# A change to a kernel

A Trainium2 kernel in raw Bass for eight cores. Each change is traced through the code before it is run; then its result is given, and at the end why.

## The inputs

From the reference program:

~~~python
D_MODEL = 1024
BATCH = 8
SEQ = 2048
DEPTH = 2
DEC_BATCH = 128
DEC_SEQ = 4
PAST_LEN = 16384
HEAD_DIM = 64
N_HEADS = D_MODEL // 128
N_KV_HEADS = 2
Q_GROUP = N_HEADS // N_KV_HEADS
WINDOW = 128
ATTN_WIDTH = N_HEADS * HEAD_DIM
KV_WIDTH = N_KV_HEADS * HEAD_DIM
SSM_WIDTH = D_MODEL // 2
GROUP_CH = 16
SSM_GROUPS = SSM_WIDTH // GROUP_CH
SSM_STATE = 64
D_FF = 4 * D_MODEL
IN_COLS = ATTN_WIDTH + 2 * KV_WIDTH + SSM_WIDTH + 2 * D_MODEL
EPS = 1e-6
DT_MIN = 0.001
DT_MAX = 0.1
NEG_INF = -1e30
def setup_inputs(seed: int = 0) -> dict:
    key = jax.random.key(seed)
    ks = jax.random.split(key, 32)
    f32 = jnp.float32
    nrm = lambda k, shape, s: jax.random.normal(k, shape, f32) * s
    rows = min(WINDOW, PAST_LEN)
    L, G, P, GC = DEPTH, SSM_GROUPS, SSM_STATE, GROUP_CH
    n_idx = jnp.arange(P, dtype=f32)
    return {
        'x_prompt': nrm(ks[0], (BATCH, SEQ, D_MODEL), 1.0),
        'x_sample': nrm(ks[1], (DEC_BATCH, DEC_SEQ, D_MODEL), 1.0),
        'cache_k': nrm(ks[2], (L, DEC_BATCH, rows, N_KV_HEADS, HEAD_DIM), 1.0),
        'cache_v': nrm(ks[3], (L, DEC_BATCH, rows, N_KV_HEADS, HEAD_DIM), 1.0),
        'state_ssm_re': nrm(ks[4], (L, DEC_BATCH, G, P), 0.5),
        'state_ssm_im': nrm(ks[5], (L, DEC_BATCH, G, P), 0.5),
        'norm1_g': 1.0 + nrm(ks[6], (L, D_MODEL), 0.02),
        'w_in': nrm(ks[7], (L, D_MODEL, IN_COLS), D_MODEL ** -0.5),
        'b_gate': nrm(ks[8], (L, 2 * D_MODEL), 0.01),
        'q_norm_g': 1.0 + nrm(ks[9], (L, HEAD_DIM), 0.02),
        'k_norm_g': 1.0 + nrm(ks[10], (L, HEAD_DIM), 0.02),
        'attn_sinks': nrm(ks[11], (L, N_HEADS), 0.5),
        'lam_re': -0.5 + nrm(ks[12], (L, G, P), 0.01),
        'lam_im': math.pi * n_idx + nrm(ks[13], (L, G, P), 0.01),
        'log_step': jax.random.uniform(ks[14], (L, G), f32, math.log(DT_MIN), math.log(DT_MAX)),
        'b_re': nrm(ks[15], (L, G, P, GC), (2 * GC) ** -0.5),
        'b_im': nrm(ks[16], (L, G, P, GC), (2 * GC) ** -0.5),
        'c_re': nrm(ks[17], (L, G, GC, P), P ** -0.5),
        'c_im': nrm(ks[18], (L, G, GC, P), P ** -0.5),
        'd_skip': nrm(ks[19], (L, SSM_WIDTH), 1.0),
        'w_glu': nrm(ks[20], (L, SSM_WIDTH, SSM_WIDTH), SSM_WIDTH ** -0.5),
        'b_glu': nrm(ks[21], (L, SSM_WIDTH), 0.01),
        'w_attn_o': nrm(ks[22], (L, ATTN_WIDTH, D_MODEL), ATTN_WIDTH ** -0.5),
        'w_ssm_o': nrm(ks[23], (L, SSM_WIDTH, D_MODEL), SSM_WIDTH ** -0.5),
        'w_out': nrm(ks[24], (L, D_MODEL, D_MODEL), D_MODEL ** -0.5),
        'norm2_g': 1.0 + nrm(ks[25], (L, D_MODEL), 0.02),
        'w_up': nrm(ks[26], (L, D_MODEL, D_FF), D_MODEL ** -0.5),
        'w_down': nrm(ks[27], (L, D_FF, D_MODEL), D_FF ** -0.5),
    }
~~~

## The kernel

This version passes the check below. Parts that the changes do not touch are left out, as marked.

~~~python
import math
import numpy as np
from contextlib import ExitStack
import concourse.bass as bass
import concourse.mybir as mybir
from concourse.bass_utils import run_bass_kernel_spmd
F32 = mybir.dt.float32
BF16 = mybir.dt.bfloat16
I32 = mybir.dt.int32
AF = mybir.ActivationFunctionType
ALU = mybir.AluOpType
NCORES = 8
D = 1024
T = 2048
NS = 64
NT = T + NS
L = 2
EPS = 1e-6
HEAD_PERM = [0, 4, 1, 5, 2, 6, 3, 7]
TWO_PI = 2.0 * math.pi
FENCED = 5
RING = 3
GELU_SCALE = 1.5957691216057308
P_G1, P_G2, P_BG, P_QKG, P_ESK, P_ESX, P_DSK, P_BGL, P_END = 0, 16, 32, 64, 68, 76, 84, 116, 124
A_CHUNKS = [("u", 8, 512), ("kv", 8, 256), ("q", 8, 512), ("ga0", 8, 512), ("ga1", 8, 512), ("ao", 4, 1024),
            ("glu", 4, 512), ("gs0", 8, 512), ("so", 4, 1024), ("gs1", 8, 512), ("out0", 8, 512), ("out1", 8, 512)]
A_COLS = sum(k * n for _, k, n in A_CHUNKS)
A_OFF = {}
_o = 0
for _n, _k, _c in A_CHUNKS:
    A_OFF[_n] = _o
    _o += _k * _c
class Count:
    def __init__(self):
        self.v = {}
    def up(self, name, n=1):
        self.v[name] = self.v.get(name, 0) + n
        return self.v[name]
    def at(self, name):
        return self.v.get(name, 0)
class Waiter:
    def __init__(self, engine):
        self.engine = engine
        self.had = {}
    def wait_ge(self, sem, value):
        if value > self.had.get(id(sem), 0):
            self.had[id(sem)] = value
            self.engine.wait_ge(sem, value)
def bc_mid(ap2, n):
    return ap2.unsqueeze(1).to_broadcast([ap2.shape[0], n, ap2.shape[1]])
def bc_last(ap2, n):
    return ap2.unsqueeze(2).to_broadcast([ap2.shape[0], ap2.shape[1], n])
def subs_of(b):
    return [(0, 512)] if b < 3 else [(0, 256), (256, 320)]
def width_of(b):
    return 512 if b < 3 else 576
FSUBS = [(0, 0, 512), (1, 512, 512), (2, 1024, 512), (3, 1536, 288), (3, 1824, 288)]
FUNITS = [(c, s) for c in range(8) for s in range(5)]
def qk_units(b):
    ns = len(subs_of(b))
    return [("k", 0, si) for si in range(ns)] + [("q", i, si) for i in range(4) for si in range(ns)]
def block_items(b):
# ... lines 63 to 75 left out
    if b == 3:
        yield ("sav", 0, 0)
    for kind in ("ga", "ao"):
        for i in range(8):
            for si in range(ns):
# ... lines 81 to 84 left out
    for i in range(4):
        for si in range(ns):
            yield ("glu", i, si)
    if b < 3:
        yield ("ss", 2, 0)
        yield ("ss", 3, 0)
    for i in range(8):
        for kind in ("gs", "so"):
            for si in range(ns):
                yield (kind, i, si)
# ... lines 95 to 97 left out
def ffn_items():
    yield ("n2", 0, 0)
    for x in range(len(FUNITS) + 1):
        if x < len(FUNITS):
            for j in range(4):
                yield ("up", x, j)
            if x < 3:
                yield ("n2", x + 1, 0)
        if x >= 1:
            for m in range(8):
                yield ("dn", x - 1, m)
def make_plan():
    num, loads, last = {}, [], []
    count = 0
    def uses(kind, i):
        if kind in ("u", "q", "ao", "glu", "so"):
            return kind
        if kind in ("k", "v", "vs"):
            return "kv"
        if kind in ("ga", "gs", "out"):
            return kind + str(i // 4)
        return None
    for l in range(L):
# ... lines 121 to 123 left out
        for b in range(4):
            mine = {}
            for name, k, n in A_CHUNKS:
                mine[name] = len(loads)
                loads.append(("a", l, b, name, k, n))
                last.append(0)
                if name == "q" and b == 3:
                    mine["cache"] = len(loads)
                    loads.append(("cache", l, b, name, 1, 4096))
# ... lines 133 to 145 left out
        for kind, x, j in ffn_items():
# ... lines 147 to 153 left out
NUM, LOADS, LAST = make_plan()
def build_program():
    nc = bass.Bass("TRN2", target_bir_lowering=False)
    def din(name, shape, dt=F32):
        return nc.dram_tensor(name, list(shape), dt, kind="ExternalInput").ap()
    def dout(name, shape, dt=F32):
        return nc.dram_tensor(name, list(shape), dt, kind="ExternalOutput").ap()
    xt = din("xt", [128, 8, NT])
    cache_k = din("cache_k", [L, 16, 128, 128])
    cache_v = din("cache_v", [L, 16, 128, 128])
    cache_kv = din("cache_kv", [L, 128, 4096])
    st_in = din("st_in", [L, 128, 512])
    wa = din("wa", [L, 128, A_COLS])
    wf = din("wf", [L, 128, 8 * 8192])
    c_par = din("c_par", [128, P_END])
    tab_p = din("tab_p", [L, 128, 48])
    tab_b = din("tab_b", [L, 128, 1024])
    tab_c = din("tab_c", [L, 128, 1024])
    c_ident = din("c_ident", [128, 128])
    c_blk64 = din("c_blk64", [128, 128])
    c_biasp = din("c_biasp", [128, 2048])
    c_biasc = din("c_biasc", [128, 32])
    c_biasnf = din("c_biasnf", [64, 512])
    yt = dout("yt", [128, 8, NT])
    kp = dout("kp", [L, 128, 128])
    vp = dout("vp", [L, 128, 128])
    hp = dout("hp", [L, 128, 32])
    ksn = dout("ksn", [L, 128, 64])
    vsn = dout("vsn", [L, 64, 128])
    kso = dout("kso", [L, 16, 124, 128])
    vso = dout("vso", [L, 16, 124, 128])
    hs = dout("hs", [L, 128, 512])
    stack = ExitStack()
    with stack:
        def sb(name, shape, dt=F32):
            return stack.enter_context(nc.sbuf_tensor(name, list(shape), dt))
        def sem(name):
            return stack.enter_context(nc.semaphore(name))
        PSUM = stack.enter_context(nc.psum_tensor("PS", [128, 8, 512], F32))
        X = sb("X", [128, 8, NT])
        WR = [sb("wr%d" % i, [128, 4096], BF16) for i in range(RING)]
        BM = sb("BM", [128, 2, 16, 128], BF16)
        CM = sb("CM", [128, 2, 16, 128], BF16)
        TM = sb("TM", [128, 16, 128], BF16)
        PH = sb("PH", [128, 2, 16, 128], BF16)
        MAGT = sb("MAGT", [128, 16, 128])
        EB = sb("EB", [128, 8, 256], BF16)
# ... lines 201 to 207 left out
        H = sb("H", [128, 2, 16, 130], BF16)
        GE = sb("GE", [128, 2, 16])
        HC = sb("HC", [128, 2, 16])
        HM = sb("HM", [128, 2, 16])
        HT = sb("HT", [128, 2, 16])
        TS = sb("TS", [128, 26, 16])
        TKI = sb("TKI", [128, 32], I32)
        XN = sb("XN", [128, 8, 576], BF16)
        SQ = [sb("SQ%d" % i, [128, 2, 576], BF16) for i in range(2)]
        RS = sb("RS", [128, 576])
        def scope(prefix, shapes):
            st = ExitStack()
            out = {}
            for name, (shape, dt) in shapes.items():
                out[name] = st.enter_context(nc.sbuf_tensor(prefix + name, list(shape), dt))
            return st, out
        sc, A1 = scope("a_", dict(
            UY=([128, 4, 576], BF16), R2=([128, 4, 576], BF16), KT=([128, 128 + 576], BF16), VTO=([128, 5, 2, 128], BF16),
            VS=([64, 128], BF16), UP=([128, 16, 144], BF16), SQh0=([128, 512], BF16), SQh1=([128, 512], BF16),
            RSq0=([128, 512], F32), RSq1=([128, 512], F32)))
        sc2, A2 = scope("a_", dict(
            GA=([128, 8, 576], BF16), PT=([128, 2, 1024], BF16), Xc0=([128, 2, 512], BF16), Xc1=([128, 2, 512], BF16),
# ... lines 230 to 249 left out
        SG = [rb[0][:, 0:512], rb[0][:, 512:1024]]
        TX = [rb[1][:, 0:512], rb[1][:, 512:1024]]
        KF = PT[:, :, :].rearrange("p a b -> p (a b)")[:, 0:1152].bitcast(F32)
        VF = Y1[0][:, :].bitcast(F32)
        Pc = PT[:, 0, 0:512]
        Pn = PT[0:64, 0, 512:1024]
        DR = PT[:, 1, 0:512].bitcast(F32)
        sq_flat = [SQ[i][:, :, :].rearrange("p a b -> p (a b)")[:, 0:1024].bitcast(F32) for i in range(2)]
        H0 = sq_flat[0].rearrange("p (c n) -> p c n", c=2)
        HS = sq_flat[1].rearrange("p (c n) -> p c n", c=2)
# ... lines 260 to 264 left out
        PQ = UP[:, :, :].rearrange("p s j -> p (s j)")[:, 0:2048].bitcast(F32).rearrange("p (t s j) -> p t s j", t=2, s=16)
# ... lines 266 to 280 left out
        pool_up = sem("pool_up")
        w_in = [sem("w_in%d" % i) for i in range(RING)]
        mm_done = sem("mm_done")
        sq_done = sem("sq_done")
# ... lines 285 to 328 left out
        hp_out = sem("hp_out")
        ga_out = sem("ga_out")
        mixa_done = sem("mixa_done")
        glu_sig = sem("glu_sig")
        st_done = sem("st_done")
        gs_out = sem("gs_out")
        mixs_done = sem("mixs_done")
        mix_done = sem("mix_done")
        res_done = sem("res_done")
        carried = sem("carried")
        relu_done = sem("relu_done")
        hf_done = sem("hf_done")
        acc_done = sem("acc_done")
        shift_out = sem("shift_out")
        y_out = sem("y_out")
        def fence(e, n):
            e.drain().then_inc(fence_in, 1)
            e.wait_ge(fence_in, FENCED * n.up("fence"))
        def by_phase(ap2, lo, m):
            return ap2[:, 128 * lo:128 * (lo + m)].rearrange("p (d t c) -> p d t c", d=m, t=4)
        def p_col(o, l, n, i):
            return par[:, o + l * n + i:o + l * n + i + 1]
        tab_mark = {}
        def sp_program(sp):
            n, w = Count(), Waiter(sp)
            sp.dma_start(out=par[:], in_=c_par[:, :]).then_inc(par_in, 16)
            sp.dma_start(out=ident[:], in_=c_ident[:, :]).then_inc(par_in, 16)
            for b in range(4):
                c0, wd = b * 512, width_of(b)
                sp.dma_start(out=X[:, :, c0:c0 + wd], in_=xt[:, :, c0:c0 + wd]).then_inc(x_in[b], 16)
                if b == 0:
                    sp.dma_start(out=P0["biasp"][:], in_=c_biasp[:, :]).then_inc(bias_in, 16)
                    sp.dma_start(out=P0["biasc"][:], in_=c_biasc[:, :]).then_inc(bias_in, 16)
                    sp.dma_start(out=P0["biasnf"][:], in_=c_biasnf[:, :]).then_inc(bias_in, 16)
            fence(sp, n)
            for l in range(L):
                sp.dma_start(out=TS[:, 0:3, :], in_=tab_p[l].rearrange("p (a s) -> p a s", a=3)).then_inc(tab_in, 16)
                sp.dma_start(out=TB["Bi"][:], in_=tab_b[l].rearrange("p (c n) -> p c n", c=2)).then_inc(tab_in, 16)
                sp.dma_start(out=TB["Ci"][:], in_=tab_c[l].rearrange("p (c n) -> p c n", c=2)).then_inc(tab_in, 16)
                w.wait_ge(ph_step, tab_mark["ph", l])
                for b in range(4):
                    g = 4 * l + b
                    ns = len(subs_of(b))
                    w.wait_ge(u_out, n.up("u", 4 * ns))
                    for i in range(4):
                        for d in range(4):
                            sp.dma_start(out=UP[32 * d:32 * d + 32, i::4, 0:128],
                                         in_=UY[32 * i:32 * i + 32, :, 128 * d:128 * d + 128]).then_inc(up_in, 16)
                            if b == 3:
                                sp.dma_start(out=UP[32 * d:32 * d + 32, i::4, 128:144],
                                             in_=UY[32 * i:32 * i + 32, :, 512 + 16 * d:528 + 16 * d]).then_inc(up_in, 16)
                    if b == 3:
                        w.wait_ge(kf_done, 2 * (l + 1))
                        sp.dma_start(out=kp[l], in_=KF[:, 384:512]).then_inc(kf_out, 16)
                        sp.dma_start(out=ksn[l], in_=KF[:, 512:576]).then_inc(kf_out, 16)
                        w.wait_ge(vf_done, 2 * (l + 1))
                        sp.dma_start(out=vp[l], in_=VF[:, 0:128]).then_inc(vf_out, 16)
                        sp.dma_start(out=vsn[l], in_=VF[0:64, 128:256]).then_inc(vf_out, 16)
                        sp.dma_start(out=H0, in_=st_in[l].rearrange("p (c n) -> p c n", c=2)).then_inc(st_got, 16)
                    w.wait_ge(yg_done, n.up("yg", 5 if b == 3 else 4))
                    for i in range(4):
                        for d in range(4):
                            sp.dma_start(out=UY[32 * i:32 * i + 32, :, 128 * d:128 * d + 128],
                                         in_=UP[32 * d:32 * d + 32, i::4, 0:128]).then_inc(yg_in, 16)
                            if b == 3:
                                sp.dma_start(out=UY[32 * i:32 * i + 32, :, 512 + 16 * d:528 + 16 * d],
                                             in_=UP[32 * d:32 * d + 32, i::4, 128:144]).then_inc(yg_in, 16)
                    if b == 3:
                        w.wait_ge(hs_step, 8 * (l + 1))
                        sp.dma_start(out=hs[l], in_=sq_flat[1]).then_inc(hs_out, 16)
                        w.wait_ge(hc_step, tab_mark["hc", l])
                        sp.dma_start(out=hp[l].rearrange("p (c s) -> p c s", c=2), in_=HC[:, :, :]).then_inc(hp_out, 16)
                        w.wait_ge(hs_out, 16 * (l + 1))
                        w.wait_ge(hp_out, 16 * (l + 1))
                fence(sp, n)
                sp.dma_start(out=kso[l], in_=cache_k[l][:, 4:128, :]).then_inc(shift_out, 16)
                sp.dma_start(out=vso[l], in_=cache_v[l][:, 4:128, :]).then_inc(shift_out, 16)
                if l < L - 1:
                    fence(sp, n)
            for s, (blk, o, wd) in enumerate(FSUBS):
                sp.wait_ge(acc_done, 8 * (len(FUNITS) * L - 5 + s + 1))
                sp.dma_start(out=yt[:, :, o:o + wd], in_=X[:, :, o:o + wd]).then_inc(y_out, 16)
            sp.wait_ge(y_out, 16 * 5)
            sp.wait_ge(shift_out, 32 * L)
            sp.wait_ge(kf_out, 32 * L)
            sp.wait_ge(vf_out, 32 * L)
            sp.wait_ge(hs_out, 16 * L)
            sp.wait_ge(hp_out, 16 * L)
        def pe_program(pe):
            n, w = Count(), Waiter(pe)
            occ = {}
            def claim(bank):
                if bank in occ:
                    w.wait_ge(*occ[bank])
            def take():
                li = n.up("load") - 1
                w.wait_ge(w_in[li % RING], 16 * (li // RING + 1))
                return WR[li % RING]
            def group(out, pairs):
                m = len(pairs) - 1
                for i, (lh, rh) in enumerate(pairs):
                    mm = pe.matmul(out, lhsT=lh, rhs=rh, start=(i == 0), stop=(i == m))
                mm.then_inc(mm_done, 1)
                n.up("mm")
            def square_sums(piece, subs):
                w.wait_ge(sq_done, n.up("sq"))
                for si, (o, wd) in enumerate(subs):
                    if piece == 0:
                        claim(6 + si)
                    for k in range(2):
                        mm = pe.matmul(PSUM[:, 6 + si, 0:wd], lhsT=oned[:, :], rhs=SQ[piece % 2][:, k, o:o + wd],
                                       start=(piece == 0 and k == 0), stop=(piece == 3 and k == 1))
                mm.then_inc(mm_done, 1)
                n.up("mm")
# ... lines 443 to 464 left out
            def ssm_x(b, gi):
                if gi == 0:
                    w.wait_ge(up_in, n.up("up", 256 * (2 if b == 3 else 1)))
                claim(6)
                claim(7)
                for i in range(4):
                    s = 4 * gi + i
                    pe.matmul(PSUM[:, 6, i * 128:(i + 1) * 128], lhsT=BM[:, 0, s, :], rhs=UP[:, s, 0:128], start=True, stop=True)
                    mm = pe.matmul(PSUM[:, 7, i * 128:(i + 1) * 128], lhsT=BM[:, 1, s, :], rhs=UP[:, s, 0:128], start=True, stop=True)
                mm.then_inc(x_done, 1)
                occ[6] = occ[7] = (xev_done, n.up("xev"))
            def ssm_y(gi):
                bank = 6 + gi % 2
                w.wait_ge(h_done, n.up("h"))
                claim(bank)
                for i in range(4):
                    s = 4 * gi + i
                    out = PSUM[:, bank, i * 128:(i + 1) * 128]
                    pe.matmul(out, lhsT=TM[:, s, :], rhs=UP[:, s, 0:128], start=True, stop=False)
                    pe.matmul(out, lhsT=CM[:, 0, s, :], rhs=H[:, 0, s, 1:129], start=False, stop=False)
                    mm = pe.matmul(out, lhsT=CM[:, 1, s, :], rhs=H[:, 1, s, 1:129], start=False, stop=True)
                mm.then_inc(y_done, 1)
                occ[bank] = (y1_done, n.up("y1"))
            def ssm_sample():
                claim(6)
                for s in range(16):
                    for c in range(2):
                        mm = pe.matmul(PSUM[:, 6, 256 * c + 16 * s:256 * c + 16 * s + 16], lhsT=BM[:, c, s, :], rhs=UP[:, s, 128:144],
                                       start=(s == 0 and c == 0), stop=(s == 15 and c == 1))
                mm.then_inc(xs_done, 1)
                w.wait_ge(h0b_done, n.up("h0b"))
# ... lines 496 to 504 left out
            def scores(b, h, qk_base):
                i, rows = h // 2, slice(64 * (h % 2), 64 * (h % 2) + 64)
                ns = len(subs_of(b))
                w.wait_ge(qk_done, qk_base + ns * (i + 2))
# ... lines 509 to 518 left out
            def values(h):
                hp_ = h % 2
                bank = 4 + hp_
                w.wait_ge(eb_done, n.up("eb"))
                w.wait_ge(v_out, n.at("v"))
                claim(bank)
                out, Pt = PSUM[:, bank, :], PT[:, hp_, :].rearrange("p (t c) -> p t c", t=4)
                for t in (0, 2, 1):
                    pe.matmul(out[:, 128 * t:128 * t + 256], lhsT=VTO[:, 1 + t, hp_, :], rhs=Pt[:, t, :], start=(t == 0), stop=False)
                pe.matmul(out[:, 384:512], lhsT=VTO[:, 4, hp_, :], rhs=Pt[:, 3, 0:128], start=False, stop=False)
                pe.matmul(out[:, 0:128], lhsT=VTO[:, 0, hp_, :], rhs=Pt[:, 3, 128:256], start=False, stop=True).then_inc(pv_done, 1)
                occ[bank] = (at_done, n.up("at"))
            def attn_sample(l):
                CKV = take()
                CKT = CKV[:, 0:2048].rearrange("p (s j) -> p s j", s=16)
                CV = CKV[:, 2048:4096].rearrange("p (s j) -> p s j", s=16)
                claim(2)
                claim(3)
                for kv in range(2):
                    rows = slice(kv * 64, (kv + 1) * 64)
                    for sl in range(16):
                        pe.matmul(PSUM[:, 2 + kv, sl:256:16], lhsT=CKT[rows, sl, :], rhs=R2[rows, :, 512 + sl:576:16],
                                  start=True, stop=True)
                    mm = pe.matmul(PSUM[0:64, 2 + kv, 256:512], lhsT=KT[rows, 128 + 512:128 + 576], rhs=R2[rows, :, 512:576],
                                   start=True, stop=True)
                mm.then_inc(sc_done, 1)
# ... lines 545 to 547 left out
                for bank, use_ones in ((4, False), (5, True)):
                    for kv in range(2):
                        rows = slice(kv * 64, (kv + 1) * 64)
                        lh = ones[0:64, 0:64] if use_ones else VS[0:64, rows]
                        pe.matmul(PSUM[rows, bank, 0:256], lhsT=lh, rhs=Pn[:, kv * 256:(kv + 1) * 256], start=True, stop=False)
                        for sl in range(16):
                            lh2 = ones[:, 0:64] if use_ones else CV[:, sl, rows]
                            mm = pe.matmul(PSUM[rows, bank, sl:256:16], lhsT=lh2, rhs=Pc[:, kv * 256 + sl:kv * 256 + 256:16],
                                           start=False, stop=(sl == 15))
                mm.then_inc(mm_done, 1)
# ... lines 558 to 560 left out
            def block(l, b):
# ... lines 562 to 573 left out
                def stat(x):
                    o, wd = subs[units[x][2]]
                    bank = 2 + x % 2
                    w.wait_ge(sqh_done, n.up("sqh"))
                    claim(bank)
                    group(PSUM[:, bank, 0:wd], [(blk64[:, :], SQh[x % 2][:, 0:wd])])
                    occ[bank] = (rsq_ln, n.up("rsq"))
                for x, (kind, i, si) in enumerate(units):
                    o, wd = subs[si]
                    bank = (4, 5, 0, 1)[x % 4]
                    if kind == "k" and Wkv is None:
                        Wkv = take()[:, 0:2048].rearrange("p (k n) -> p k n", k=8)
                    if kind == "q" and Wq is None:
                        Wq = take()[:, :].rearrange("p (k n) -> p k n", k=8)
                    claim(bank)
# ... lines 589 to 591 left out
                    if x:
                        stat(x - 1)
                    if x == 3 * ns - 1 and b > 0:
                        ssm_x(b, 0)
                bank = (4, 5, 0, 1)[len(units) % 4]
# ... lines 597 to 625 left out
                def dense(pairs, wd, name, sm):
                    bank = d[0] % 6
                    d[0] += 1
                    claim(bank)
                    group(PSUM[:, bank, 0:wd], pairs)
                    occ[bank] = (sm, n.up(name))
# ... lines 632 to 688 left out
            def ffn(l):
                Hf = [B["H0"], B["H1"]]
                def x2(blk, k, o, wd):
                    return XN[:, k, 0:512] if blk == 0 else B["XN2"][:, k, o - 512:o - 512 + wd]
                def norm2(blk):
                    for piece in range(4):
                        square_sums(piece, subs_of(blk))
                W = {}
# ... lines 697 to 737 left out
        def act_program(act):
            n, w = Count(), Waiter(act)
            def copy(out, in_):
                return act.activation(out=out, in_=in_, func=AF.Copy)
            def sq_piece(number, blk, piece):
                c0, wd = 512 * blk, width_of(blk)
                w.wait_ge(mm_done, n.at("sums%d" % (piece % 2)))
                act.activation(out=SQ[piece % 2][:, :, 0:wd], in_=X[:, 2 * piece:2 * piece + 2, c0:c0 + wd], func=AF.Square).then_inc(sq_done, 1)
                n.v["sums%d" % (piece % 2)] = number
            def rs(num3, subs):
                w.wait_ge(mm_done, num3)
                w.wait_ge(xn_done, 8 * n.at("norms"))
                for si, (o, wd) in enumerate(subs):
                    act.activation(out=RS[:, o:o + wd], in_=PSUM[:, 6 + si, 0:wd], func=AF.Ln, bias=EPS).then_inc(rs_ln, 1)
                for si, (o, wd) in enumerate(subs):
                    w.wait_ge(rs_ln, n.up("rs_ln"))
                    act.activation(out=RS[:, o:o + wd], in_=RS[:, o:o + wd], func=AF.Exp, scale=-0.5).then_inc(rs_done, 1)
                n.up("norms")
            def tables_first(l):
                w.wait_ge(tab_in, 48 * (l + 1))
                act.activation(out=TS[:, 2, :], in_=TS[:, 2, :], func=AF.Exp).then_inc(tab_act, 1)
            def tables_trig(l):
                w.wait_ge(tab_step, tab_mark["T1", l])
                act.activation(out=TS[:, 3, :], in_=TS[:, 4, :], func=AF.Exp).then_inc(tab_act, 1)
                w.wait_ge(tab_step, tab_mark["ANG", l])
                act.activation(out=TS[:, 10:12, :], in_=TS[:, 6:8, :], func=AF.Sin).then_inc(tab_act, 1)
            def tables_bm(l):
                for c in range(2):
                    for gi in range(4):
                        x = n.up("bx")
                        w.wait_ge(bx_turned, x)
                        copy(BM[:, c, 4 * gi:4 * gi + 4, :], PSUM[:, 7 - (4 * c + gi) % 2, :].rearrange("p (s j) -> p s j", s=4)).then_inc(bm_out, 1)
            def block(l, b):
# ... lines 771 to 773 left out
                if b > 0:
                    w.wait_ge(st_done, n.at("glu"))
                for i in range(4):
                    for si, (o, wd) in enumerate(subs):
# ... lines 778 to 783 left out
                def square(x):
                    kind, i, si = units[x]
                    o, wd = subs[si]
                    w.wait_ge(mm_done, num(kind, i, si))
                    if x >= 2:
                        w.wait_ge(mm_done, num("st", x - 2))
                    act.activation(out=SQh[x % 2][:, 0:wd], in_=PSUM[:, (4, 5, 0, 1)[x % 4], 0:wd], func=AF.Square).then_inc(sqh_done, 1)
                def root(x):
                    o, wd = subs[units[x][2]]
                    w.wait_ge(mm_done, num("st", x))
                    i = n.up("rsq")
                    if x >= 2:
                        w.wait_ge(qk_done, i - 2)
                    elif b > 0:
                        w.wait_ge(mix_done, n.at("mix"))
                    act.activation(out=RSq[x % 2][:, 0:wd], in_=PSUM[:, 2 + x % 2, 0:wd], func=AF.Ln, bias=EPS).then_inc(rsq_ln, 1)
                    w.wait_ge(rsq_ln, i)
                    act.activation(out=RSq[x % 2][:, 0:wd], in_=RSq[x % 2][:, 0:wd], func=AF.Exp, scale=-0.5).then_inc(rsq_done, 1)
                def states(gi):
                    w.wait_ge(x_done, n.up("x"))
                    if gi >= 2:
                        w.wait_ge(h_done, 4 * g + gi - 1)
                    elif g > 0:
                        w.wait_ge(h_done, 4 * g)
                    copy(Xc[gi % 2][:, :, :], PSUM[:, 6:8, :]).then_inc(xev_done, 1)
# ... lines 809 to 836 left out
                def exps(h):
                    w.wait_ge(s_done, n.up("s"))
                    if h >= 2:
                        w.wait_ge(pv_done, 8 * g + h - 1)
                    elif g > 0:
                        w.wait_ge(pv_done, 8 * g)
                    if b == 3 and h == 0:
                        w.wait_ge(kf_out, 32 * (l + 1))
                        w.wait_ge(qk_done, n.at("rsq"))
                    act.activation(out=PT[:, h % 2, :], in_=PSUM[:, 2:4, :].rearrange("p a c -> p (a c)"), func=AF.Exp).then_inc(exp_done, 1)
                def denominators(i):
                    w.wait_ge(pv_done, 8 * g + 2 * i + 2)
                    if i >= 2:
                        w.wait_ge(at_done, 8 * g + 2 * (i - 1))
                    else:
                        w.wait_ge(qk_done, n.at("rsq"))
                    LD = RSq[i % 2]
                    c = P_ESX + 4 * l + i
                    act.activation(out=LD[0:64, :], in_=PSUM[64:128, 4, :], func=AF.Ln, bias=par[64:128, c:c + 1])
                    act.activation(out=LD[64:128, :], in_=PSUM[0:64, 5, :], func=AF.Ln, bias=par[0:64, c:c + 1]).then_inc(den_ln, 1)
                    w.wait_ge(den_ln, n.up("den"))
                    act.activation(out=LD[:, :], in_=LD[:, :], func=AF.Exp, scale=-1.0).then_inc(den_done, 1)
# ... lines 859 to 870 left out
                def gelu(wd):
                    i = n.up("gel")
                    w.wait_ge(gel_step, 3 * i)
                    T = T1[(i - 1) % 2]
                    act.activation(out=T[:, 0:wd], in_=T[:, 0:wd], func=AF.Sigmoid, scale=GELU_SCALE).then_inc(gelu_sig, 1)
# ... lines 876 to 899 left out
                for i in range(4):
                    for si, (o, wd) in enumerate(subs):
                        x = n.up("glu")
                        w.wait_ge(mm_done, num("glu", i, si))
                        if x - base > 2:
                            w.wait_ge(st_done, x - 2)
# ... lines 906 to 914 left out
                for i in range(8):
                    for si, (o, wd) in enumerate(subs):
# ... lines 917 to 920 left out
                        else:
                            w.wait_ge(st_done, n.at("glu"))
                        act.activation(out=SG[x % 2][:, 0:wd], in_=PSUM[:, d % 6, 0:wd], func=AF.Sigmoid,
                                       bias=p_col(P_BG, l, 16, 8 + i)).then_inc(gs_out, 1)
# ... lines 925 to 930 left out
                def squares(blk, lo):
                    for piece in (lo, lo + 1):
                        sq_piece(NUM[l, 9, "n2", blk, piece], blk, piece)
# ... lines 934 to 974 left out
        def dve_program(dve):
            n, w = Count(), Waiter(dve)
            def tt(out, a, b, o):
                return dve.tensor_tensor(out=out, in0=a, in1=b, op=o)
            def stt(out, a, s, b, o0, o1):
                return dve.scalar_tensor_tensor(out=out, in0=a, scalar=s, in1=b, op0=o0, op1=o1)
            def norm(dst, blk, gcol):
                c0, wd = 512 * blk, width_of(blk)
                w.wait_ge(rs_done, n.up("rs", len(subs_of(blk))))
                for k in range(8):
                    stt(dst(k), X[:, k, c0:c0 + wd], par[:, gcol + k:gcol + k + 1], RS[:, 0:wd], ALU.mult, ALU.mult).then_inc(xn_done, 1)
            def then(inst, mark=None):
                x = n.up("tab")
                inst.then_inc(tab_step, 1)
                if mark is not None:
                    tab_mark[mark] = x
                dve.wait_ge(tab_step, x)
            def T_(out, a, b, o, mark=None):
                then(tt(out, a, b, o), mark)
            def S_(out, a, s1, o1, mark=None):
                then(dve.tensor_scalar(out=out, in0=a, scalar1=s1, scalar2=None, op0=o1), mark)
            def C_(out, a, mark=None):
                then(dve.tensor_copy(out=out, in_=a), mark)
            LR, LI, LS, MG, T1_, T2_ = (TS[:, i, :] for i in (0, 1, 2, 3, 4, 5))
            ANG = TS[:, 6:8, :]
            KFt = TS[:, 8:10, :]
            SN, CS = TS[:, 10, :], TS[:, 11, :]
            CR, CI, T3_ = TS[:, 12, :], TS[:, 13, :], TS[:, 14, :]
            AP = {(c, k): TS[:, 15 + 2 * (k - 1) + c, :] for k in range(1, 5) for c in range(2)}
            MAG4, P4c, P4s = TS[:, 23, :], TS[:, 24, :], TS[:, 25, :]
            M1 = TS[:, 12:14, :]
            KI = TKI[:, :].rearrange("p (a s) -> p a s", a=2)
# ... lines 1007 to 1055 left out
            def sv(ap2):
                return ap2.rearrange("p (s c) -> p s c", s=16)
# ... lines 1058 to 1063 left out
                def cmul(outr, outi, ar, ai, br, bi, mark=None):
                    T_(q1, ar, br, ALU.mult)
                    T_(q2, ai, bi, ALU.mult)
                    T_(outr, q1, q2, ALU.subtract)
                    T_(q1, ar, bi, ALU.mult)
                    T_(q2, ai, br, ALU.mult)
                    T_(outi, q1, q2, ALU.add, mark)
# ... lines 1071 to 1091 left out
            def tables_t(l):
                w.wait_ge(k_lag, l + 1)
                kl = PSUM[:, 7, :].rearrange("p (s c) -> p s c", s=16)
                for d0 in range(4):
                    for k in range(4 - d0):
                        d1 = d0 + k
                        q_ = 3 - k
                        C_(TM[32 * d0:32 * d0 + 32, :, 32 * d1:32 * d1 + 32], kl[32 * q_:32 * q_ + 32, :, :],
                           ("TM", l) if (d0, k) == (3, 0) else None)
# ... lines 1101 to 1116 left out
            def ph(c, gi):
                return PH[:, c, 4 * gi:4 * gi + 4, :].rearrange("p s j -> p (s j)")
# ... lines 1119 to 1171 left out
            def gelu_head(l, gi, sample=False):
                i = n.up("gelu")
                Y, T = Y1[(i - 1) % 2], T1[(i - 1) % 2]
# ... lines 1175 to 1198 left out
            def gelu_tail(gi, sample=False):
                i = n.up("gelt")
                Y, T = Y1[(i - 1) % 2], T1[(i - 1) % 2]
                w.wait_ge(gelu_sig, i)
                if sample:
                    tt(UP[:, :, 128:144], Y[:, 0:256].rearrange("p (s j) -> p s j", s=16), T[:, 0:256].rearrange("p (s j) -> p s j", s=16),
                       ALU.mult).then_inc(yg_done, 1)
                else:
                    tt(UP[:, 4 * gi:4 * gi + 4, 0:128], Y[:, :].rearrange("p (s j) -> p s j", s=4), T[:, :].rearrange("p (s j) -> p s j", s=4),
                       ALU.mult).then_inc(yg_done, 1)
# ... lines 1209 to 1231 left out
            def block(l, b):
# ... lines 1233 to 1251 left out
                def mask(h):
                    w.wait_ge(exp_done, 8 * g + h + 1)
                    pv = PT[:, h % 2, :].rearrange("p (t c) -> p t c", t=4)
                    tt(pv, pv, bc_mid(EB[:, h, :], 4), ALU.mult).then_inc(eb_done, 1)
                def attn(i):
                    w.wait_ge(den_done, 4 * g + i + 1)
                    tt(R2[0:64, i, 0:512], PSUM[0:64, 4, :], RSq[i % 2][0:64, :], ALU.mult).then_inc(at_done, 1)
                    tt(R2[64:128, i, 0:512], PSUM[64:128, 5, :], RSq[i % 2][64:128, :], ALU.mult).then_inc(at_done, 1)
                for h in range(8):
                    mask(h)
                    if h < 6:
                        step(1)
                    elif h == 6:
                        step(2)
                    else:
                        step(2)
                    if h >= 2 and h % 2 == 0:
                        attn(h // 2 - 1)
                attn(3)
# ... lines 1271 to 1299 left out
                def mixa(i):
                    for si, (o, wd) in enumerate(subs):
                        w.wait_ge(mm_done, num("ao", i, si))
                        tt(GA[:, i, o:o + wd], GA[:, i, o:o + wd], PSUM[:, d[0] % 6, 0:wd], ALU.mult).then_inc(mixa_done, 1)
                        d[0] += 1
# ... lines 1305 to 1323 left out
                for i in range(4):
                    for si, (o, wd) in enumerate(subs):
                        x = n.up("glu")
                        w.wait_ge(glu_sig, x)
                        nd, lo = (4, 0) if b < 3 else (2, 2 * si)
# ... lines 1329 to 1333 left out
                for i in range(8):
                    d += ns
                    for si, (o, wd) in enumerate(subs):
                        x = n.up("gs")
                        w.wait_ge(gs_out, x)
                        w.wait_ge(mm_done, num("so", i, si))
                        if x > 2:
                            w.wait_ge(mix_done, x - 2)
# ... lines 1342 to 1352 left out
            def ffn(l):
                def norm2(blk):
                    c0, wd = 512 * blk, width_of(blk)
                    dst = (lambda k: XN[:, k, 0:512]) if blk == 0 else (lambda k: B["XN2"][:, k, c0 - 512:c0 - 512 + wd])
                    norm(dst, blk, P_G2 + 8 * l)
                norm2(0)
                norm2(1)
                for x, (c, s) in enumerate(FUNITS):
                    blk, o, wd = FSUBS[s]
                    if c == 0 and s < 2:
                        norm2(s + 2)
                    for m in range(8):
# ... lines 1365 to 1384 left out
                w.wait_ge(ph_step, tab_mark["ph", l])
                for b in range(4):
                    block(l, b)
                fence(dve, n)
                ffn(l)
                if l < L - 1:
                    fence(dve, n)
        def pool_program(pool):
            n, w = Count(), Waiter(pool)
            def load(upto):
                while n.at("load") < min(upto, len(LOADS)):
                    li = n.up("load") - 1
                    kind, l, b, name, k, cols = LOADS[li]
                    if li >= RING:
                        w.wait_ge(mm_done, LAST[li - RING])
                    if kind == "a":
                        src = wa[l][:, A_OFF[name]:A_OFF[name] + k * cols]
                    elif kind == "cache":
                        src = cache_kv[l]
                    else:
                        src = wf[l][:, b * 8192 + (4096 if kind == "dn" else 0):b * 8192 + (8192 if kind == "dn" else 4096)]
                    pool.dma_start(out=WR[li % RING][:, 0:k * cols], in_=src).then_inc(w_in[li % RING], 16)
            def phases(l):
                P4c, P4s = TS[:, 24, :], TS[:, 25, :]
                def then(inst):
                    x = n.up("ph")
                    inst.then_inc(ph_step, 1)
                    pool.wait_ge(ph_step, x)
                def T_(out, a, b, o):
                    then(pool.tensor_tensor(out=out, in0=a, in1=b, op=o))
                w.wait_ge(tab_step, tab_mark["P4", l])
                then(pool.tensor_copy(out=PHc32[:, :, 0], in_=P4c))
                then(pool.tensor_copy(out=PHs32[:, :, 0], in_=P4s))
                m = 1
                while m < 128:
# ... lines 1420 to 1431 left out
                    m *= 2
                then(pool.tensor_copy(out=PH[:, 0, :, :], in_=PHc32))
                then(pool.tensor_copy(out=PH[:, 1, :, :], in_=PHs32))
                then(pool.tensor_copy(out=P4c, in_=PHc32[:, :, 127]))
                then(pool.tensor_copy(out=P4s, in_=PHs32[:, :, 127]))
            def block(l, b):
                g = 4 * l + b
# ... lines 1439 to 1445 left out
                if b < 3:
                    pool.tensor_copy(out=KT[:, 0:128], in_=KT[:, 512:640]).then_inc(carried, 1)
                    pool.tensor_copy(out=VTO[:, 0, :, :], in_=VTO[:, 4, :, :]).then_inc(carried, 1)
                load(base + 10 + extra)
                def mix(i):
                    for o, wd in subs_of(b):
                        x = n.up("mix")
                        w.wait_ge(mixs_done, x)
                        pool.tensor_tensor(out=GA[:, i, o:o + wd], in0=GA[:, i, o:o + wd], in1=TX[x % 2][:, 0:wd], op=ALU.add).then_inc(mix_done, 1)
                for i in range(8):
                    mix(i)
# ... lines 1457 to 1460 left out
            def ffn(l):
                base = n.at("blocks")
                load(base + 3)
                for x, (c, s) in enumerate(FUNITS):
                    blk, o, wd = FSUBS[s]
                    if x >= 2:
                        w.wait_ge(mm_done, NUM[l, 9, "dn", x - 2, 7])
                    for j in range(4):
                        i = n.up("up")
                        w.wait_ge(relu_done, i)
                        R = B["R%d" % (j % 2)]
                        pool.tensor_tensor(out=B["H%d" % (x % 2)][:, j, 0:wd], in0=R[:, 0:wd], in1=R[:, 0:wd], op=ALU.mult).then_inc(hf_done, 1)
                    if s == 4:
                        load(base + 2 * c + 4)
                    if s == 0 and c > 0:
                        load(base + 2 * (c - 1) + 5)
                n.up("blocks", 16)
            load(3)
            pool.dma_start(out=blk64[:], in_=c_blk64[:, :]).then_inc(blk_in, 16)
            fence(pool, n)
            for l in range(L):
                pool.memset(KT[:, 0:128], 0.0).then_inc(carried, 1)
                pool.memset(VTO[:, 0, :, :], 0.0).then_inc(carried, 1)
                pool.memset(VTO[:, 1:5, 0, 64:128], 1.0)
                pool.memset(VTO[:, 1:5, 1, 0:64], 1.0).then_inc(pool_up, 1)
                phases(l)
                for b in range(4):
                    block(l, b)
                fence(pool, n)
                ffn(l)
                if l < L - 1:
                    fence(pool, n)
        for l_ in range(L):
            tab_mark["ph", l_] = (l_ + 1) * (2 + 6 * 8 + 4)
# ... lines 1495 to 1500 left out
_NC_CACHE = {}
ORDER = np.arange(128).reshape(32, 4).T.reshape(128)
TOK = np.concatenate([128 * b + ORDER for b in range(16)])
def _consts():
# ... lines 1505 to 1519 left out
    biasc = np.zeros((128, 32), np.float32)
    for kv in range(2):
        for hq in range(4):
            h = kv * 4 + hq
            for qi in range(4):
                jj = np.arange(128)
                biasc[:, kv * 16 + hq * 4 + qi] = np.where(jj >= qi, -slopes[h] * (128 + qi - jj), -30000.0)
    biasnf = np.full((64, 512), -30000.0, np.float32)
    for ip in range(4):
        for slp in range(16):
            r = ip * 16 + slp
            for kv in range(2):
                for hq in range(4):
                    h = kv * 4 + hq
                    for qi in range(ip, 4):
                        biasnf[r, kv * 256 + hq * 64 + qi * 16 + slp] = -slopes[h] * (qi - ip)
    return dict(c_ident=ident, c_blk64=blk, c_biasp=biasp.reshape(128, 2048), c_biasc=biasc, c_biasnf=biasnf)
def _tiles(w, k):
    n = w.shape[1]
    return w.reshape(k, 128, n).transpose(1, 0, 2).reshape(128, k * n)
def kernel(**inp):
    f = lambda a: np.ascontiguousarray(np.asarray(a), dtype=np.float32)
    qperm = np.concatenate([np.arange(h * 64, (h + 1) * 64) for h in HEAD_PERM])
    w_in, w_glu, w_ao, w_so = f(inp['w_in']), f(inp['w_glu']), f(inp['w_attn_o']), f(inp['w_ssm_o'])
    w_out, w_up, w_down = f(inp['w_out']), f(inp['w_up']), f(inp['w_down'])
    wa = np.zeros((L, 128, A_COLS), np.float32)
    wf = np.zeros((L, 128, 8 * 8192), np.float32)
    for l in range(L):
        m = w_in[l]
        part = dict(u=m[:, 768:1280], kv=m[:, 512:768], q=m[:, 0:512][:, qperm], ga0=m[:, 1280:1792], ga1=m[:, 1792:2304],
                    ao=w_ao[l][qperm], glu=w_glu[l], gs0=m[:, 2304:2816], so=w_so[l], gs1=m[:, 2816:3328],
                    out0=w_out[l][:, 0:512], out1=w_out[l][:, 512:1024])
        for name, k, n in A_CHUNKS:
            wa[l][:, A_OFF[name]:A_OFF[name] + k * n] = _tiles(part[name], k)
        for c in range(8):
            wf[l][:, c * 8192:c * 8192 + 4096] = _tiles(w_up[l][:, c * 512:(c + 1) * 512], 8)
# ... lines 1556 to 1558 left out
    for l in range(L):
# ... lines 1560 to 1569 left out
        par[:, P_DSK + 16 * l:P_DSK + 16 * l + 16] = np.tile(f(inp['d_skip'])[l].reshape(16, 32).T, (4, 1))
        par[:, P_BGL + 4 * l:P_BGL + 4 * l + 4] = f(inp['b_glu'])[l].reshape(4, 128).T
    sp = lambda a: a.reshape(16, 128).T
# ... lines 1573 to 1575 left out
    for l in range(L):
# ... lines 1577 to 1579 left out
        for c, (bn, cn) in enumerate((("b_re", "c_re"), ("b_im", "c_im"))):
            bb = f(inp[bn])[l].reshape(16, 2, 64, 16)
            cc = f(inp[cn])[l].reshape(16, 2, 16, 64)
            for gl in range(2):
                tab_b[l, gl * 64:(gl + 1) * 64, c, :, gl, :] = bb[:, gl].transpose(1, 0, 2)
                tab_c[l, gl * 64:(gl + 1) * 64, c, :, gl, :] = cc[:, gl].transpose(2, 0, 1)
    shared = dict(wa=wa, wf=wf, c_par=par, tab_p=tab_p, tab_b=tab_b.reshape(L, 128, 1024), tab_c=tab_c.reshape(L, 128, 1024))
    shared.update(_consts())
    x_prompt, x_sample = f(inp['x_prompt']), f(inp['x_sample'])
# ... lines 1589 to 1592 left out
    for c in range(NCORES):
        m = dict(shared)
        rows = slice(c * 16, (c + 1) * 16)
        xs = x_sample[rows].transpose(1, 0, 2).reshape(NS, D)
        xall = np.concatenate([x_prompt[c][TOK], xs], axis=0)
# ... lines 1598 to 1609 left out
    R = list(res.results)
# ... lines 1611 to 1634 left out
~~~

## The check

Each version is built for the chip and then run in the instruction-level simulator with its race detector on. The run must end, and the outputs must be finite and agree with the reference within bounds. A version can fail by a data race, a semaphore race, a deadlock, NaN or inf, wrong values, a read of memory that it has not written, or a refusal by the build. The simulator fills memory that was never written with NaN and refuses most reads of bytes that still belong to an earlier tile.

## Change 1, to the kernel above

~~~diff
--- before.py
+++ after.py
@@ -174,6 +174,7 @@
     c_biasp = din("c_biasp", [128, 2048])
     c_biasc = din("c_biasc", [128, 32])
     c_biasnf = din("c_biasnf", [64, 512])
+    wab = nc.dram_tensor("wab", [L, 128, A_COLS], BF16, kind="Internal").ap()
     yt = dout("yt", [128, 8, NT])
     kp = dout("kp", [L, 128, 128])
     vp = dout("vp", [L, 128, 128])
@@ -341,6 +342,8 @@
         acc_done = sem("acc_done")
         shift_out = sem("shift_out")
         y_out = sem("y_out")
+        wab_out = [sem("wab_out%d" % i) for i in range(RING)]
+        wab_cast = sem("wab_cast")
         def fence(e, n):
             e.drain().then_inc(fence_in, 1)
             e.wait_ge(fence_in, FENCED * n.up("fence"))
@@ -361,10 +364,20 @@
                     sp.dma_start(out=P0["biasc"][:], in_=c_biasc[:, :]).then_inc(bias_in, 16)
                     sp.dma_start(out=P0["biasnf"][:], in_=c_biasnf[:, :]).then_inc(bias_in, 16)
             fence(sp, n)
+            def keep(names):
+                for name in names:
+                    li = n.up("kept") - 1
+                    _, l, b, nm, k, cols = LOADS[li]
+                    assert (l, b, nm) == (0, 0, name)
+                    w.wait_ge(w_in[li % RING], 16 * (li // RING + 1))
+                    sp.dma_start(out=wab[0][:, A_OFF[name]:A_OFF[name] + k * cols],
+                                 in_=WR[li % RING][:, 0:k * cols]).then_inc(wab_out[li % RING], 16)
             for l in range(L):
                 sp.dma_start(out=TS[:, 0:3, :], in_=tab_p[l].rearrange("p (a s) -> p a s", a=3)).then_inc(tab_in, 16)
                 sp.dma_start(out=TB["Bi"][:], in_=tab_b[l].rearrange("p (c n) -> p c n", c=2)).then_inc(tab_in, 16)
                 sp.dma_start(out=TB["Ci"][:], in_=tab_c[l].rearrange("p (c n) -> p c n", c=2)).then_inc(tab_in, 16)
+                if l == 0:
+                    keep(("u", "kv", "q"))
                 w.wait_ge(ph_step, tab_mark["ph", l])
                 for b in range(4):
                     g = 4 * l + b
@@ -385,6 +398,8 @@
                         sp.dma_start(out=vp[l], in_=VF[:, 0:128]).then_inc(vf_out, 16)
                         sp.dma_start(out=vsn[l], in_=VF[0:64, 128:256]).then_inc(vf_out, 16)
                         sp.dma_start(out=H0, in_=st_in[l].rearrange("p (c n) -> p c n", c=2)).then_inc(st_got, 16)
+                    if g == 0:
+                        keep(("ga0", "ga1", "ao", "glu"))
                     w.wait_ge(yg_done, n.up("yg", 5 if b == 3 else 4))
                     for i in range(4):
                         for d in range(4):
@@ -393,6 +408,8 @@
                             if b == 3:
                                 sp.dma_start(out=UY[32 * i:32 * i + 32, :, 512 + 16 * d:528 + 16 * d],
                                              in_=UP[32 * d:32 * d + 32, i::4, 128:144]).then_inc(yg_in, 16)
+                    if g == 0:
+                        keep(("gs0", "so", "gs1", "out0", "out1"))
                     if b == 3:
                         w.wait_ge(hs_step, 8 * (l + 1))
                         sp.dma_start(out=hs[l], in_=sq_flat[1]).then_inc(hs_out, 16)
@@ -409,6 +426,8 @@
                 sp.wait_ge(acc_done, 8 * (len(FUNITS) * L - 5 + s + 1))
                 sp.dma_start(out=yt[:, :, o:o + wd], in_=X[:, :, o:o + wd]).then_inc(y_out, 16)
             sp.wait_ge(y_out, 16 * 5)
+            for i in range(RING):
+                sp.wait_ge(wab_out[i], 16 * 4)
             sp.wait_ge(shift_out, 32 * L)
             sp.wait_ge(kf_out, 32 * L)
             sp.wait_ge(vf_out, 32 * L)
@@ -1397,8 +1416,14 @@
                     kind, l, b, name, k, cols = LOADS[li]
                     if li >= RING:
                         w.wait_ge(mm_done, LAST[li - RING])
-                    if kind == "a":
+                    if RING <= li < RING + 12:
+                        w.wait_ge(wab_out[li % RING], 16 * (li // RING))
+                    if kind == "a" and (l, b) == (0, 0):
                         src = wa[l][:, A_OFF[name]:A_OFF[name] + k * cols]
+                    elif kind == "a":
+                        if l > 0 and b == 0:
+                            w.wait_ge(wab_cast, 16 * 12)
+                        src = wab[l][:, A_OFF[name]:A_OFF[name] + k * cols]
                     elif kind == "cache":
                         src = cache_kv[l]
                     else:
@@ -1474,6 +1499,10 @@
                         load(base + 2 * c + 4)
                     if s == 0 and c > 0:
                         load(base + 2 * (c - 1) + 5)
+                    if l < L - 1 and x >= 6 and x % 2 == 0 and x // 2 - 3 < 12:
+                        name, k, cols = A_CHUNKS[x // 2 - 3]
+                        part = slice(A_OFF[name], A_OFF[name] + k * cols)
+                        pool.dma_start(out=wab[l + 1][:, part], in_=wa[l + 1][:, part]).then_inc(wab_cast, 16)
                 n.up("blocks", 16)
             load(3)
             pool.dma_start(out=blk64[:], in_=c_blk64[:, :]).then_inc(blk_in, 16)
~~~

### Trace

1. The hunks, in order.
 - `wab`: new internal DRAM tensor [2, 128, A_COLS] in BF16.
 - Semaphores: `wab_out[0..2]` and `wab_cast` are added.
 - SP: `keep(names)` copies ring slots `WR[li % 3]` to `wab[0]`, waiting on `w_in` and raising `wab_out`. It is called with 3 names after the layer 0 table loads, 4 before the `yg_done` wait at g = 0, and 5 after the `yg_in` copies at g = 0.
 - SP tail: waits each `wab_out[i]` for 64.
 - Pool `load`: li 3..14 also wait on `wab_out`. Weight chunks other than those of (0, 0) read `wab`. Layer 1, b = 0 waits `wab_cast` for 192.
 - Pool `ffn`: 12 DRAM-to-DRAM DMAs `wa[l + 1]` to `wab[l + 1]`.

2. Operands. `keep` moves BF16 SBUF to BF16 DRAM from SP, with no cast. The `ffn` copies go from F32 to BF16 on Pool. The Trainium skill (DMA page) ties a cast during DMA to the GpSimd-issued path, so the cast is on the legal side. Later loads are BF16 to BF16 on Pool, also legal. Each row is at most 4096 contiguous elements over 128 partitions: few descriptors. SBUF does not grow. Four semaphores are added to a block of 76 source lines of them, against the 256 on the core, of which some are reserved.

3. Numbering. The order of `A_CHUNKS` is u, kv, q, ga0, ga1, ao, glu, gs0, so, gs1, out0, out1. For l = 0, b = 0 `make_plan` appends them as li 0..11 (lines 121 to 123 are left out, but Pool's `load(3)` and PE's `take` count the same list). The three `keep` calls name exactly 3 + 4 + 5 of them in this order, so `assert (l, b, nm) == (0, 0, name)` holds. The l and b unpacked in `keep` are local, and the loop variables outside are untouched.

4. Is the slot that SP reads filled, and by the right load? For li = 0 SP waits `w_in[0]` for 16; li = 4 waits `w_in[1]` for 32; li = 11 waits `w_in[2]` for 64. These are the values PE uses in `take`. Could the next load into the slot overwrite it under SP's read, or raise `w_in` early? Load li + 3 first executes `w.wait_ge(wab_out[li % RING], 16 * (li // RING))`: load 3 wants `wab_out[0]` at 16 (keep 0), load 7 wants `wab_out[1]` at 32 (keep 4), load 14 wants `wab_out[2]` at 64 (keep 11). Overwriters 3..14 match keeps 0..11 exactly. PE's read of the same slot stays covered by `LAST[li - RING]`, and two readers do not conflict.

5. Can a `wab_out` wait be met by mixed increments? The DMA page warns that two transfers in flight on one semaphore can fill each other's count. Keep li + 3 needs `w_in` from load li + 3, which needs keep li complete. So at most one keep per slot semaphore is in flight. Each wait closes on one transfer.

6. Who writes `wab[0]` before block 1 reads it? Load 12 + c reads chunk c, and its slot is c % 3. Load 12 waits `wab_out[0]` for 64, meaning keeps 0, 3, 6, 9; load 13 waits `wab_out[1]` for 64 (1, 4, 7, 10); load 14 waits `wab_out[2]` for 64. Load 12 reads u (keep 0), complete; load 16 reads ga1 (keep 4), complete since load 13. After 14, Pool has seen all twelve. While load 12 runs, keeps 10 and 11 may still write other columns; the byte ranges interleave row by row but share nothing. Last use: b = 3 out1, still `wab[0]`, with no later writer.

7. Can the first keep group stop the machine? `load(3)` runs before Pool's fence, and loads 0..2 need no wait. The table DMAs are already issued, so `w_in` reaches 16 on each slot and SP continues to `ph_step`.

8. Second group: is there a cycle? SP now holds back the `yg_in` copies until load 6 (glu) lands. Load 6 needs `LAST[3]`, the last ga0 matmul, and keep 3, issued just before in the same group. In `block_items`, `ga` and `ao` are yielded before `glu`. The `yg_in` data is UY as glu input; its readers belong to the glu stage, which itself needs load 6. Loads 3, 4 and 5 need `LAST[0..2]`, which are u, kv and q, and keeps 0..2. Pool's early lines 1439 to 1445 are left out, so whether one of them issues load 6 is not seen; the printed dependency has no arrow from `yg_in` back to it.

9. Pool's `load(base + 10 + extra)` reaches li 9 with base 0, provided extra is 0 at b = 0 (its definition is left out). Load 7 wants keep 4, load 8 keep 5, load 9 keep 6 and `LAST[6]`. All three keeps are in the second group, before `yg_done`. After them SP issues the `yg_in` copies, PE runs glu, and load 9 goes. No cycle.

10. Third group. Keep 7 needs load 7, keep 8 load 8, keep 9 load 9: all issued above. Load 10 needs `LAST[7]` and keep 7; load 11 needs `LAST[8]` and keep 8. The gs, so and mix work is done by PE, ACT, DVE and Pool without SP. Pool's loads after `mix` are left out, but out0 and out1 had to be loaded for PE. SP then meets `u_out` of block 1, whose weights are load 12, later than load 11. Load 12 wants keep 9, already possible. It closes.

11. The casts. At l = 0, x = 6 gives chunk 0, x = 16 chunk 5, x = 28 chunk 11; x = 30 gives 12 and is refused. So 12 DMAs and a total of 192. They write disjoint columns of `wab[1]`. Sharing one semaphore is safe because the sole wait is for the complete total.

12. Could the wait for 192 come before the twelfth issue, hanging Pool? In `ffn`, 16 loads are its own. At x = 30 (c = 6, s = 0) the call is base + 15, at x = 34 base + 16: still FFN. At x = 35 (c = 7, s = 0) it is base + 17, whose last entry is layer 1's u. Pool waits there, seven units after x = 28. The casts depend on nothing but the queue. The wait resolves, and every layer 1 load follows it on Pool.

13. Tail and values: keeps give four increments per slot, so 64 is reached. The ring already held BF16 cast from F32, and both new routes make that same single cast, so the matmul inputs stay as they were.

14. Forecast: no fault found. The riskiest new access is block 1's read of `wab[0]` and the overwrite of the kept slot; `w.wait_ge(wab_out[li % RING], 16 * (li // RING))` closes both. Residual risk is in Pool's unseen load calls around the second keep. A pass is expected.

Verdict before the run: it passes the check (chance of passing: 89 in 100).

### Result

The version passed the check. It also gave the right result on a Trainium2 chip.

## Why change 1 passed

A near version failed with a semaphore race:

~~~text
SemaphoreRace: Pool (I-7611) waits for semaphore $181 wab_out >= 16, which can be met by SP (I-8890) (incremented it to 16) and also by SP (I-8894) (incremented it to 48): on hardware the wait may pass after either.
~~~

From that version to this one:

~~~diff
--- before.py
+++ after.py
@@ -343,5 +343,5 @@
         shift_out = sem("shift_out")
         y_out = sem("y_out")
-        wab_out = sem("wab_out")
+        wab_out = [sem("wab_out%d" % i) for i in range(RING)]
         wab_cast = sem("wab_cast")
         def fence(e, n):
@@ -372,5 +372,5 @@
                     w.wait_ge(w_in[li % RING], 16 * (li // RING + 1))
                     sp.dma_start(out=wab[0][:, A_OFF[name]:A_OFF[name] + k * cols],
-                                 in_=WR[li % RING][:, 0:k * cols]).then_inc(wab_out, 16)
+                                 in_=WR[li % RING][:, 0:k * cols]).then_inc(wab_out[li % RING], 16)
             for l in range(L):
                 sp.dma_start(out=TS[:, 0:3, :], in_=tab_p[l].rearrange("p (a s) -> p a s", a=3)).then_inc(tab_in, 16)
@@ -427,5 +427,6 @@
                 sp.dma_start(out=yt[:, :, o:o + wd], in_=X[:, :, o:o + wd]).then_inc(y_out, 16)
             sp.wait_ge(y_out, 16 * 5)
-            sp.wait_ge(wab_out, 16 * 12)
+            for i in range(RING):
+                sp.wait_ge(wab_out[i], 16 * 4)
             sp.wait_ge(shift_out, 32 * L)
             sp.wait_ge(kf_out, 32 * L)
@@ -1417,5 +1418,5 @@
                         w.wait_ge(mm_done, LAST[li - RING])
                     if RING <= li < RING + 12:
-                        w.wait_ge(wab_out, 16 * (li - RING + 1))
+                        w.wait_ge(wab_out[li % RING], 16 * (li // RING))
                     if kind == "a" and (l, b) == (0, 0):
                         src = wa[l][:, A_OFF[name]:A_OFF[name] + k * cols]
~~~

The easiest place to break is the refill of a ring slot that SP is still copying out. `keep` reads `WR[li % RING]`, and Pool's load three entries later overwrites it. `w.wait_ge(wab_out[li % RING], 16 * (li // RING))` makes load 3 wait for keep 0 alone, and load 14 for keeps 2, 5, 8 and 11.

The deciding rule is on the Trainium skill's DMA page: a completion semaphore counts engines that finish independently, so two transfers in flight on one semaphore can fill each other's count. With one semaphore per slot this cannot happen. Keep li + 3 waits on `w_in` from load li + 3, and that load waits for keep li, so each `wab_out` has one copy in flight.

The near version had one `wab_out` and waited `16 * (li - RING + 1)`. Keeps 0, 1 and 2 go out together, with no wait on `wab_out` between them. The message shows Pool's wait for 16, by its value that of load 3 (likely), being met by I-8890 or by I-8894, which brings the count to 48. On hardware that wait could pass with keep 0 unfinished, and load 3 would then write over bytes still being read. That corruption itself is not run.

The slot waits also complete the data: by load 14 Pool has seen all twelve keeps, before later `wab[0]` chunks are read.

The trace in hindsight. The forecast was right. Step 5 decided it: at most one keep per slot semaphore is in flight, which is the property the near version lacked; steps 4 and 6 supply the slot pairing and the order of the reads from `wab[0]`.

Recounted: load 7 waits for 32 and load 14 for 64, the casts go out at x = 6 to 28, and layer 1's u load comes at x = 35.

Steps 3, 8, 9 and 10 lean on left-out lines: the start of the load list, Pool's early loads in `block`, the value of `extra`, and Pool's loads after `mix`. The pass settles the doubt about a hang there in the simulator. The reported chip run separately gave the right result.

To carry over. When a copy out of a ring slot must finish before the slot's refill, check that any copy which raises the semaphore the refill waits on, and which that wait does not count, is ordered after the wait or after the copies it counts. One semaphore per slot meets this where each slot's next copy depends on its refill.
